# A change to a kernel

A Trainium2 kernel in raw Bass. Each change is traced through the code before it is run; then its result is given, and at the end why.

## The inputs

From the reference program:

~~~python
D_MODEL = 1024
BATCH = 1
SEQ = 128
DEPTH = 2
DEC_BATCH = 1
DEC_SEQ = 1024
PAST_LEN = 128
GRID_W = 64
N_MIXERS = 2
N_HYENA = (DEPTH + 1) // 2
N_SSD = DEPTH // 2
RMS_EPS = 1e-6
HY_SHORT_W = 3
HY_EMB = 33
HY_BANDS = (HY_EMB - 1) // 2
HY_HIDDEN = 64
HY_SHORT_DECAY_FRAC = 0.3
HY_LONG_DECAY_FRAC = 1.5
HY_DECAY_TARGET = 1e-2
HY_MAX_DECAY = math.log(HY_DECAY_TARGET) / HY_SHORT_DECAY_FRAC
HY_MIN_DECAY = math.log(HY_DECAY_TARGET) / HY_LONG_DECAY_FRAC
SSD_D_INNER = 2 * D_MODEL
SSD_HEAD_DIM = 64
SSD_HEADS = SSD_D_INNER // SSD_HEAD_DIM
SSD_GROUPS = 4
SSD_STATE = 128
SSD_CONV_W = 5
SSD_CHUNK = 128
SSD_XBC = SSD_D_INNER + 2 * SSD_GROUPS * SSD_STATE
SSD_IN = SSD_D_INNER + SSD_XBC + 2 * SSD_HEADS
N_EXPERTS = 16
EXPERT_FF = 1024
EC_FACTOR = 2
kernel_name = 'hybrid_hyena_ssd_expert_choice_dit_step'
~~~

The reference program's inputs, by name, type and shape:

~~~text
x_prompt: float32 [1, 128, 1024]
x_sample: float32 [1, 1024, 1024]
state_ssd: float32 [1, 1, 2, 32, 64, 128]
c: float32 [1, 1024]
c_ctx: float32 [1024]
norm_g: float32 [2, 2, 1024]
ada_w: float32 [2, 1024, 6144]
ada_b: float32 [2, 6144]
hy_in_w: float32 [1, 1024, 3072]
hy_in_b: float32 [1, 3072]
hy_short_w: float32 [1, 3, 3072]
hy_short_b: float32 [1, 3072]
hy_f_w1: float32 [1, 33, 64]
hy_f_b1: float32 [1, 64]
hy_f_w2: float32 [1, 64, 64]
hy_f_b2: float32 [1, 64]
hy_f_w3: float32 [1, 64, 2048]
hy_f_freq: float32 [1, 64]
hy_f_bias: float32 [1, 1024]
hy_out_w: float32 [1, 1024, 1024]
ssd_in_w: float32 [1, 1024, 5184]
ssd_conv_w: float32 [1, 5, 3072]
ssd_conv_b: float32 [1, 3072]
ssd_dt_bias: float32 [1, 2, 32]
ssd_A_log: float32 [1, 2, 32]
ssd_D: float32 [1, 32]
ssd_norm_g: float32 [1, 2048]
ssd_out_w: float32 [1, 2048, 1024]
moe_router: float32 [2, 1024, 16]
moe_w_gate: float32 [2, 16, 1024, 1024]
moe_w_up: float32 [2, 16, 1024, 1024]
moe_w_down: float32 [2, 16, 1024, 1024]
final_norm_g: float32 [1024]
~~~

## The kernel

This version passes the check below. Parts that the changes do not touch are left out, as marked.

~~~python
from contextlib import ExitStack
import numpy as np
import concourse.bass as bass
from concourse import mybir
F32 = mybir.dt.float32
F32R = mybir.dt.float32r
U32 = mybir.dt.uint32
ALU = mybir.AluOpType
ACT = mybir.ActivationFunctionType
AX = mybir.AxisListType
P = 128
D = 1024
KD = D // P
TILES = 9
# ... lines 15 to 46 left out
class Chain:
    def __init__(self, eng, sem, base=0):
        self.eng, self.sem, self.base, self.n = eng, sem, base, 0
# ... lines 50 to 53 left out
    def link(self, ins):
        self.eng.wait_ge(self.sem, self.step(ins))
# ... lines 56 to 62 left out
    def sb(self, name, shape, dt=F32):
        return self.ctx.enter_context(self.nc.sbuf_tensor(self.prefix + name, shape, dt))
    def psum(self, name="banks"):
        return self.ctx.enter_context(self.nc.psum_tensor(self.prefix + name, [P, 8, HALF], F32))
    def sem(self, name):
        sem = self.nc.alloc_semaphore(name=self.prefix + name)
        self.sems.append(sem)
        return sem
def phase_modulation(nc, io, keep):
    ada = io["ada_w"].rearrange("l (k p) n -> p l k n", p=P)
    RING = 3
    COLUMNS = 6 * D // HALF
    with ExitStack() as ctx:
# ... lines 76 to 78 left out
        w = m.sb("w", [P, RING, KD, HALF])
# ... lines 80 to 90 left out
        s_w = [m.sem(f"w_in{i}") for i in range(RING)]
# ... lines 92 to 101 left out
        with nc.Block() as block:
            @block.sync
            def _(sp):
                sp.dma_start(cond_rows[0:8, :], io["c_ctx"].rearrange("(k p) -> k p", p=P)).then_inc(s_c, 16)
                sp.dma_start(cond_rows[8:16, :], io["c"][0].rearrange("(k p) -> k p", p=P)).then_inc(s_c, 16)
                filt.load(sp)
                for r in range(RING):
                    sp.dma_start(w[:, r, :, :], ada[:, 0, :, r * HALF:(r + 1) * HALF]).then_inc(s_w[r], 16)
                with sp.Fori(1, COLUMNS // RING) as i:
                    for r in range(RING):
                        sp.wait_ge(s_acc, i * RING + (r - RING + 1))
                        sp.dma_start(w[:, r, :, :], ada[:, 0, :, bass.ds((i * RING + r) * HALF, HALF)]).then_inc(s_w[r], 16)
# ... lines 114 to 131 left out
            def _(pe):
                pe.wait_ge(keep["s_const"], 16)
                pe.wait_ge(s_c, 32)
                pe.transpose(pb[:, 0, 0:16], cond_rows[:, :], keep["ident"][0:16, 0:16]).then_inc(s_ct, 1)
                pe.wait_ge(s_silu, 2)
                for layer in range(2):
                    filt.products(pe, pb, layer)
                    with pe.Fori(layer * COLUMNS // RING // 2, (layer + 1) * COLUMNS // RING // 2) as i:
                        for r in range(RING):
                            pe.wait_ge(s_w[r], i * 16 + 16)
                            pe.wait_ge(s_row, i * RING + (r - RING + 1 if layer else 0))
                            for k in range(KD):
                                ins = pe.matmul(pb[0:2, 1 + r, :], cond_t[:, k, :], w[:, r, k, :],
                                                start=(k == 0), stop=(k == KD - 1))
                            ins.then_inc(s_acc, 1)
                pe.wait_ge(filt.s_arg, 2)
                pe.wait_ge(s_stage, 16 * (len(keep["param_rows"]) + 2))
                for n, cnt in enumerate(keep["param_counts"]):
                    pe.transpose(pb[:, 4 + n // 4, (n % 4) * P:(n % 4) * P + cnt], stage[0:cnt, n, :],
                                 keep["ident"][0:cnt, 0:cnt]).then_inc(s_tr, 1)
                pe.wait_ge(s_back, 32)
                for c in range(2):
                    pe.transpose(pb[:, 6, c * P:c * P + 48], mrows[:, c, :], keep["ident"][0:48, 0:48]).then_inc(s_tr, 1)
            @block.vector
            def _(dve):
                ch = Chain(dve, s_dve)
                ch.link(dve.memset(keep["eps"][:, :], EPS))
                dve.wait_ge(s_bias, 64)
                for layer in range(2):
                    filt.angles(dve, pb, layer)
                    with dve.Fori(layer * COLUMNS // RING // 2, (layer + 1) * COLUMNS // RING // 2) as i:
                        for r in range(RING):
                            dve.wait_ge(s_acc, i * RING + (r + 1))
                            at = bass.ds((i * RING + r) * HALF, HALF)
                            dve.tensor_tensor(rows[:, at], pb[0:2, 1 + r, :], bias[:, at], ALU.add).then_inc(s_row, 1)
                dve.wait_ge(s_row, COLUMNS)
                dve.scalar_tensor_tensor(a_row[:, :], rows[:, 4 * D:5 * D], 1.0, gain[:, :], ALU.add, ALU.mult).then_inc(s_arow, 1)
                dve.wait_ge(s_tr, 6)
                for n, cnt in enumerate(keep["param_counts"]):
                    dve.tensor_copy(keep["prm"][:, n, 0:cnt], pb[:, 4 + n // 4, (n % 4) * P:(n % 4) * P + cnt]
                                    ).then_inc(s_done, 1)
                modulation_columns(dve, keep, 0, pb[:, 6, :], s_done)
def modulation_in(eng, io, layer, bias, gain, s_bias):
    for c in range(2):
        eng.dma_start(bias[c:c + 1, :], io["ada_b"][layer:layer + 1, :]).then_inc(s_bias, 16)
        eng.dma_start(gain[c:c + 1, :], io["norm_g"][layer, 1:2, :]).then_inc(s_bias, 16)
def modulation_out(sp, io, layer, rows, a_row, mrows, s_out, s_back):
    for which, src in ((V_G1, 2), (V_B2, 3), (V_G2, 5)):
        sp.dma_start(io["vec_dram"][layer, :, which, :], rows[:, src * D:(src + 1) * D]).then_inc(s_out, 16)
    sp.dma_start(io["vec_dram"][layer, :, V_A2, :], a_row[:, :]).then_inc(s_out, 16)
    sp.dma_start(io["mod_dram"][layer], rows[:, :]).then_inc(s_out, 16)
    sp.wait_ge(s_out, 5 * 16)
    for c in range(2):
        sp.dma_start(mrows[:, c, :], io["mod_dram"][layer, c].rearrange("(r p) -> r p", p=P)).then_inc(s_back, 16)
def modulation_columns(dve, keep, layer, bank, s_done):
    at = layer * 48
    for c in range(2):
        dve.tensor_copy(keep["mod"][:, c, at:at + 48], bank[:, c * P:c * P + 48]).then_inc(s_done, 1)
    dve.wait_ge(s_done, 2 if layer else 6)
    for c in range(2):
        dve.scalar_tensor_tensor(keep["gain1"][:, layer, c, :], keep["mod"][:, c, at + 8:at + 16], 1.0,
                                 keep["prm"][:, 3, layer * 8:layer * 8 + 8], ALU.add, ALU.mult)
def phase_norm(nc, io, keep, layer):
# ... lines 195 to 211 stand in the diff
        s_xn = m.sem("scaled")
        s_tr = m.sem("transposed")
        s_ea = m.sem("evicted_act")
        s_ed = m.sem("evicted_dve")
        s_hi = m.sem("leading_ready")
        s_lo = m.sem("trailing_ready")
        h_hi, h_lo = keep["hT"]
        def src(t):
            if layer:
                return x_rows[t]
            return io["x_prompt"][0] if t == 0 else io["x_sample"][0, (t - 1) * P:t * P, :]
        def args(t, k):
            c = CTX if t == 0 else LATENT
            return keep["gain1"][:, layer, c, k:k + 1], keep["mod"][:, c, layer * 48 + k:layer * 48 + k + 1]
        with nc.Block() as block:
# ... lines 227 to 262 stand in the diff
                def tile_evict(t):
                    act.wait_ge(s_tr, t + 1)
                    if t >= 2:
                        act.wait_ge(s_lo, t - 1)
                    for k in range(0, 4):
                        gain, shift = args(t, k)
                        act.activation(hf[:, t % 2, k, :], pb[:, 2 * (t % 2) + k // 4, (k % 4) * P:(k % 4 + 1) * P],
                                       ACT.Identity, bias=shift, scale=gain).then_inc(s_ea, 1)
                def tile_lead(t):
                    act.wait_ge(s_ea, 4 * t + 4)
                    act.wait_ge(s_ed, 4 * t + 4)
                    act.activation(h_hi[:, :, t * P:(t + 1) * P], hf[:, t % 2, :, :], ACT.Copy).then_inc(s_hi, 1)
                tile_stats(0)
                for t in range(TILES + 2):
                    if t + 1 < TILES:
                        tile_stats(t + 1)
                    if 1 <= t <= TILES:
                        tile_evict(t - 1)
                    if t >= 2:
                        tile_lead(t - 2)
            @block.tensor
            def _(pe):
                for t in range(TILES):
                    pe.wait_ge(s_xn, t + 1)
                    if t >= 2:
                        pe.wait_ge(s_ea, 4 * (t - 1))
                        pe.wait_ge(s_ed, 4 * (t - 1))
                    for k in range(KD):
                        ins = pe.transpose(pb[:, 2 * (t % 2) + k // 4, (k % 4) * P:(k % 4 + 1) * P],
                                           xn[:, t % 2, k * P:(k + 1) * P], keep["ident"][:, :])
                    ins.then_inc(s_tr, 1)
# ... lines 294 to 303 stand in the diff
                    dve.wait_ge(s_rt, t + 1)
                    dve.reciprocal(st[:, b, 2:3], st[:, b, 1:2]).then_inc(s_rc, 1)
# ... lines 306 to 312 stand in the diff
                        dve.wait_ge(s_lo, t - 1)
                    for k in range(4, KD):
                        gain, shift = args(t, k)
                        dve.tensor_scalar(hf[:, t % 2, k, :], pb[:, 2 * (t % 2) + k // 4, (k % 4) * P:(k % 4 + 1) * P],
                                          gain, shift, ALU.mult, ALU.add).then_inc(s_ed, 1)
                def tile_rest(t):
                    dve.wait_ge(s_hi, t + 1)
                    dve.tensor_tensor(h_lo[:, :, t * P:(t + 1) * P], hf[:, t % 2, :, :],
                                      h_hi[:, :, t * P:(t + 1) * P].bitcast(F32), ALU.subtract).then_inc(s_lo, 1)
                for t in range(TILES + 3):
                    tile_position(t + 1)
                    if t < TILES:
                        tile_scale(t)
                    if t >= 3:
                        tile_rest(t - 3)
                    if 1 <= t <= TILES:
                        tile_evict(t - 1)
def phase_hyena_in(nc, io, keep):
    win = io["hy_in_w"][0].rearrange("(k p) (s j c) -> p k s j c", p=P, s=3, c=P)
    PARTS = (1, 2, 0)
    with ExitStack() as ctx:
        m = Mem(nc, ctx, "hyin_")
        w = m.sb("w", [P, 2, KD, 3, P])
        split = m.sb("w_split", [P, 2, 2, KD, P], F32R)
        pad = m.sb("pad", [P, 2, GAPPED + 2])
        mid = m.sb("mid", [P, 2, GAPPED])
        out = m.sb("out", [P, 3, GAPPED])
        u = m.sb("u", [P, 2, GAPPED])
        u_rows = m.sb("u_rows", [P, 2, TILES, P])
        pb = m.psum()
        s_w = [m.sem(f"w_in{b}") for b in range(2)]
        s_hi = m.sem("w_leading")
        s_lo = m.sem("w_trailing")
        s_mm = m.sem("projected")
        s_zero = m.sem("pads_zero")
        s_ev = m.sem("padded")
        s_mid = m.sem("mid_tap")
        s_cv = m.sem("convolved")
        s_dve = m.sem("dve")
        s_u = m.sem("u_ready")
        s_tr = m.sem("u_transposed")
        s_ur = m.sem("u_rows_ready")
        s_x0 = [m.sem(f"x0_stored{b}") for b in range(2)]
        s_us = [m.sem(f"u_stored{b}") for b in range(2)]
        prm = keep["prm"]
        x0_dram, u_dram = io["x0_dram"], io["u_dram"]
        def bank(b, n):
            return 3 * ((b + n) % 2)
        with nc.Block() as block:
            @block.sync
            def _(sp):
                for b in range(2):
                    for part in PARTS:
                        sp.dma_start(w[:, b, :, part, :], win[:, :, part, b, :]).then_inc(s_w[b], 16)
                with sp.Fori(1, 4) as i:
                    for b in range(2):
                        sp.wait_ge(s_lo, i * 6 - 3 * (1 - b))
                        for part in PARTS:
                            sp.dma_start(w[:, b, :, part, :], win[:, :, part, i * 2 + b, :]).then_inc(s_w[b], 16)
            @block.tensor
            def _(pe):
                def project(b, i):
                    for n in range(3):
# ... lines 376 to 445 left out
            def _(dve):
# ... lines 447 to 457 left out
                def tiles(i, is_last):
                    ch = Chain(dve, s_dve, i * 6)
                    for b in range(2):
                        for n, part in enumerate(PARTS):
# ... lines 462 to 466 left out
                            ch.link(dve.scalar_tensor_tensor(mid[:, pd, :], pad[:, pd, 0:GAPPED], first, mid[:, pd, :],
# ... lines 468 to 504 left out
class Filter:
# ... lines 506 to 521 left out
    def load(self, eng):
        io, s_in = self.io, self.s_in
        eng.dma_start(self.z[:, :], io["zfeat"]).then_inc(s_in, 16)
        eng.dma_start(self.w1[:, :], io["hy_f_w1"][0]).then_inc(s_in, 16)
        eng.dma_start(self.w2[:, :], io["hy_f_w2"][0]).then_inc(s_in, 16)
        for n, name in enumerate(("hy_f_b1", "hy_f_b2", "hy_f_freq")):
            eng.dma_start(self.col[:, n:n + 1], io[name].rearrange("a h -> h a")).then_inc(s_in, 16)
# ... lines 529 to 539 left out
    def angles(self, dve, pb, layer):
        ch = Chain(dve, self.s_dve, layer * (2 + len(self.pieces) + 4))
        arg, turns, col = self.arg, self.turns, self.col
        if layer == 0:
            dve.wait_ge(self.s_in, 96)
            for n in range(2):
                ch.link(dve.tensor_tensor(col[:, 3 + n:4 + n], col[:, n:n + 1], col[:, 2:3], ALU.mult))
        else:
            dve.wait_ge(self.s_sin, 1)
        for n, (at, width) in enumerate(self.pieces):
            dve.wait_ge(self.s_mm, layer * len(self.pieces) + n + 1)
            last = ch.step(dve.tensor_scalar(arg[:, at:at + width], pb[0:HY_HID, self.BANKS[n], 0:width], col[:, 2:3],
                                             col[:, 3 + layer:4 + layer], ALU.mult, ALU.add))
        dve.wait_ge(self.s_dve, last)
        ch.link(dve.tensor_scalar(turns[:, :], arg[:, :], 1 / (2 * np.pi), ROUND, ALU.mult, ALU.add))
        ch.link(dve.tensor_scalar(turns[:, :], turns[:, :], ROUND, None, ALU.subtract))
        ch.link(dve.scalar_tensor_tensor(arg[:, :], turns[:, :], -TWO_PI_HI, arg[:, :], ALU.mult, ALU.add))
        ch.link(dve.scalar_tensor_tensor(arg[:, :], turns[:, :], -TWO_PI_LO, arg[:, :], ALU.mult, ALU.add))
# ... lines 558 to 565 left out
def phase_long_conv(nc, io, keep):
    FW = 2 * 256 + 9 * 256
    with ExitStack() as ctx:
# ... lines 569 to 612 left out
        DVE_STEPS = 19 + 9 + BLOCKS * 5 + 4 + CT_HALF * 15
# ... lines 614 to 617 left out
        with nc.Block() as block:
# ... lines 619 to 733 left out
            def _(dve):
                tt_ = dve.tensor_tensor
                with dve.Fori(0, 2) as h:
                    ch = Chain(dve, s_dve, h * DVE_STEPS)
                    step, link = ch.step, ch.link
                    def done():
                        dve.wait_ge(s_dve, ch.base + ch.n)
# ... lines 741 to 854 left out
                    assert ch.n == DVE_STEPS, ch.n
def phase_hyena_out(nc, io, keep):
    x_rows = io["x_dram"].rearrange("(t p) d -> t p d", p=P)
    with ExitStack() as ctx:
# ... lines 859 to 862 left out
        xr = m.sb("x", [P, 3, D])
# ... lines 864 to 868 left out
        s_x = [m.sem(f"x_in{b}") for b in range(3)]
# ... lines 870 to 872 left out
        s_st = [m.sem(f"x_stored{b}") for b in range(3)]
        with nc.Block() as block:
            @block.sync
            def _(sp):
# ... lines 877 to 884 left out
                for t in range(TILES):
                    b = t % 3
                    if t >= 3:
                        sp.wait_ge(s_st[b], 16 * (t // 3))
                    sp.dma_start(xr[:, b, :], x_rows[t]).then_inc(s_x[b], 16)
            @block.scalar
            def _(act):
# ... lines 892 to 895 left out
                for t in range(TILES):
                    act.wait_ge(s_sum, t + 1)
                    act.dma_start(x_rows[t], xr[:, t % 3, :]).then_inc(s_st[t % 3], 16)
                for b in range(3):
                    act.wait_ge(s_st[b], 48)
# ... lines 901 to 914 left out
            def _(dve):
                dve.wait_ge(s_gate, 32)
                for t in range(TILES):
# ... lines 918 to 920 left out
                    dve.wait_ge(s_x[t % 3], 16 * (t // 3 + 1))
                    dve.wait_ge(s_t, t + 1)
                    dve.tensor_tensor(xr[:, t % 3, :], xr[:, t % 3, :], t1[:, t % 2, :], ALU.add).then_inc(s_sum, 1)
PIECES = 6
# ... lines 925 to 928 left out
class NextModulation:
    COLUMNS = 6 * D // HALF
    def __init__(self, m, io, keep, pb):
# ... lines 932 to 937 left out
        self.s_bias = m.sem("mod_bias_in")
        self.s_w = [m.sem(f"mod_w_in{j}") for j in range(PIECES)]
        self.s_acc = m.sem("mod_piece_summed")
        self.s_sb = m.sem("mod_piece_in_sbuf")
        self.s_row = m.sem("mod_piece_in_rows")
        self.s_arow = m.sem("mod_gain_ready")
        self.s_out = m.sem("mod_in_dram")
        self.s_back = m.sem("mod_rows_back")
        self.s_tr = m.sem("mod_transposed")
        self.s_done = m.sem("mod_columns_kept")
    def bank(self, n):
        return 3 if n >= TILES // 2 and n % 2 else 7
    def load(self, sp, n):
        ada = self.io["ada_w"].rearrange("l (k p) n -> p l k n", p=P)
        sp.dma_start(self.keep["ring"][:, n % PIECES, :, :], ada[:, 1, :, n * HALF:(n + 1) * HALF]
                     ).then_inc(self.s_w[n % PIECES], 16)
    def load_first(self, sp):
        self.load(sp, 0)
        modulation_in(sp, self.io, 1, self.rows, self.gain, self.s_bias)
    def load_rest(self, sp):
        for n in range(PIECES, self.COLUMNS):
            sp.wait_ge(self.s_acc, n - PIECES + 1)
            self.load(sp, n)
    def product(self, pe, n):
        pe.wait_ge(self.s_w[n % PIECES], 16 * (n // PIECES + 1))
        before = n - 1 if self.bank(n) == self.bank(n - 1) else n - 2
        if n and before >= 0:
            pe.wait_ge(self.s_sb, before + 1)
        for k in range(KD):
            ins = pe.matmul(self.pb[0:2, self.bank(n), :], self.keep["cond_t"][:, k, :], self.keep["ring"][:, n % PIECES, k, :],
                            start=(k == 0), stop=(k == KD - 1))
        ins.then_inc(self.s_acc, 1)
    def fetch_piece(self, act, n):
        act.wait_ge(self.s_acc, n + 1)
        if n >= 2:
            act.wait_ge(self.s_row, n - 1)
        act.activation(self.product_[:, n % 2, :], self.pb[0:2, self.bank(n), :], ACT.Copy).then_inc(self.s_sb, 1)
    def keep_piece(self, pool, n):
        if n == 0:
            pool.wait_ge(self.s_bias, 64)
        pool.wait_ge(self.s_sb, n + 1)
        at = slice(n * HALF, (n + 1) * HALF)
        pool.tensor_tensor(self.rows[:, at], self.product_[:, n % 2, :], self.rows[:, at], ALU.add).then_inc(self.s_row, 1)
    def gains(self, pool):
        pool.wait_ge(self.s_row, self.COLUMNS)
        pool.tensor_tensor(self.a_row[:, :], self.rows[:, 4 * D:5 * D], self.gain[:, :], ALU.mult).then_inc(self.s_arow, 1)
        pool.wait_ge(self.s_arow, 1)
        pool.tensor_tensor(self.a_row[:, :], self.a_row[:, :], self.gain[:, :], ALU.add).then_inc(self.s_arow, 1)
    def out(self, sp):
        sp.wait_ge(self.s_row, self.COLUMNS)
        sp.wait_ge(self.s_arow, 2)
        modulation_out(sp, self.io, 1, self.rows, self.a_row, self.mrows, self.s_out, self.s_back)
    def turn(self, pe):
        pe.wait_ge(self.s_back, 32)
        for c in range(2):
            pe.transpose(self.pb[:, 1, c * P:c * P + 48], self.mrows[:, c, :], self.keep["ident"][0:48, 0:48]
                         ).then_inc(self.s_tr, 1)
    def columns(self, dve):
        dve.wait_ge(self.s_tr, 2)
        modulation_columns(dve, self.keep, 1, self.pb[:, 1, :], self.s_done)
def phase_route(nc, io, keep, layer):
    x_rows = io["x_dram"].rearrange("(t p) d -> t p d", p=P)
# ... lines 1000 to 1006 stand in the diff
        vec = m.sb("vec", [P, 2, 2, D])
        wr = m.sb("router", [P, KD, EXPERTS])
        st = m.sb("stats", [P, 2, 8])
        ex = m.sb("ex", [P, 2, EXPERTS])
        aff = m.sb("aff", [P, 2, EXPERTS])
        cur = m.sb("cur", [EXPERTS, 2, TOK])
        vals = m.sb("vals", [EXPERTS, CAP_LAT + CAP_CTX])
        idx = m.sb("idx", [EXPERTS, CAP_LAT + CAP_CTX], U32)
        idxf = m.sb("idxf", [EXPERTS, CAP_LAT + CAP_CTX])
# ... lines 1016 to 1022 stand in the diff
        s_h = m.sem("h_ready")
        s_hs = [m.sem(f"h_stored{b}") for b in range(2)]
        s_tr = m.sem("h_transposed")
        s_ht = m.sem("ht_ready")
        s_lg = m.sem("logits")
        s_mx = m.sem("max_ready")
        s_ex = m.sem("exp_ready")
        s_af = m.sem("affinity")
        s_at = m.sem("affinity_transposed")
        s_ct = m.sem("affinity_kept")
        s_top = m.sem("slots_chosen")
        s_it = m.sem("slots_transposed")
        with nc.Block() as block:
            @block.sync
            def _(sp):
                for t in range(2):
                    sp.dma_start(xr[:, t, :], x_rows[t]).then_inc(s_x[t], 16)
                sp.dma_start(wr[:, :, :], io["moe_router"][layer].rearrange("(k p) e -> p k e", p=P)).then_inc(s_vec, 16)
                for c in range(2):
                    for n, which in enumerate((V_A2, V_B2)):
                        sp.dma_start(vec[:, c, n, :], io["vec_dram"][layer, c, which:which + 1, :].partition_broadcast(P)
                                     ).then_inc(s_vec, 16)
# ... lines 1045 to 1054 stand in the diff
                    if nxt:
                        sp.wait_ge(nxt.s_acc, PIECES + j + 1)
                    sp.dma_start(keep["ring"][:, j, :, :], expert_piece(io, layer, j, 0)).then_inc(keep["s_ring"][j], 16)
                if nxt:
                    nxt.out(sp)
                for b in range(2):
                    sp.wait_ge(s_hs[b], 16 * (5 - b))
            @block.gpsimd
            def _(pool):
                for t in range(TILES):
                    pool.wait_ge(s_h, t + 1)
                    pool.dma_start(h_rows[t], hr[:, t % 2, :]).then_inc(s_hs[t % 2], 16)
                    if nxt and t % 2:
                        nxt.keep_piece(pool, t // 2)
                if nxt:
                    for n in range(TILES // 2, nxt.COLUMNS):
                        nxt.keep_piece(pool, n)
                    nxt.gains(pool)
            @block.scalar
# ... lines 1074 to 1085 stand in the diff
                def turned(t):
                    act.wait_ge(s_tr, t + 1)
                    if t >= 2:
                        act.wait_ge(s_lg, t - 1)
                    act.activation(ht[:, t % 2, :, :].rearrange("p (a k) c -> p a (k c)", a=2),
                                   pb[:, 2 * (t % 2):2 * (t % 2) + 2, :], ACT.Copy).then_inc(s_ht, 1)
                def exps(t):
                    b = t % 2
                    act.wait_ge(s_mx, t + 1)
                    act.activation(ex[:, b, :], pb[:, 4 + b, 0:EXPERTS], ACT.Exp, bias=st[:, b, 3:4],
                                   accum_out=st[:, b, 4:5]).then_inc(s_ex, 1)
                stats(0)
                for t in range(TILES + 2):
                    if t + 1 < TILES:
                        stats(t + 1)
                    if 1 <= t <= TILES:
                        turned(t - 1)
                    if t >= 2:
                        exps(t - 2)
                    if nxt and t % 2 and t >= 3:
                        nxt.fetch_piece(act, t // 2 - 1)
                if nxt:
                    for n in range(TILES // 2, nxt.COLUMNS):
                        nxt.fetch_piece(act, n)
            @block.tensor
            def _(pe):
                pe.wait_ge(s_vec, 80)
                def logits(t):
                    b = t % 2
                    pe.wait_ge(s_ht, t + 1)
                    if t >= 2:
                        pe.wait_ge(s_ex, t - 1)
                    for k in range(KD):
                        ins = pe.matmul(pb[:, 4 + b, 0:EXPERTS], ht[:, b, k, :], wr[:, k, :],
                                        start=(k == 0), stop=(k == KD - 1))
                    ins.then_inc(s_lg, 1)
                def affinities(t):
                    b = t % 2
                    pe.wait_ge(s_af, t + 1)
                    if t >= 1:
                        pe.wait_ge(s_ct, t)
                    pe.transpose(pb[0:EXPERTS, 6, 0:P], aff[:, b, :], keep["ident"][:, :]).then_inc(s_at, 1)
                for t in range(TILES + 2):
                    if t < TILES:
                        pe.wait_ge(s_h, t + 1)
                        if t >= 2:
                            pe.wait_ge(s_ht, t - 1)
                        for k in range(KD):
                            ins = pe.transpose(pb[:, 2 * (t % 2) + k // 4, (k % 4) * P:(k % 4 + 1) * P],
                                               hr[:, t % 2, k * P:(k + 1) * P], keep["ident"][:, :])
                        ins.then_inc(s_tr, 1)
                    if 1 <= t <= TILES:
                        logits(t - 1)
                    if t >= 2:
                        affinities(t - 2)
                    if nxt and t % 2 and t < TILES:
                        nxt.product(pe, t // 2)
                if nxt:
                    pe.wait_ge(s_ht, TILES)
                    for n in range(TILES // 2, nxt.COLUMNS):
                        nxt.product(pe, n)
                pe.wait_ge(s_top, 1)
                pe.transpose(pb[:, 0, 0:EXPERTS], vals[:, 0:P], keep["ident"][0:EXPERTS, 0:EXPERTS])
                pe.transpose(pb[:, 0, 16:16 + EXPERTS], idxf[:, 0:P], keep["ident"][0:EXPERTS, 0:EXPERTS])
                pe.transpose(pb[0:CAP_CTX, 0, 32:32 + EXPERTS], vals[:, P:], keep["ident"][0:EXPERTS, 0:EXPERTS])
                pe.transpose(pb[0:CAP_CTX, 0, 48:48 + EXPERTS], idxf[:, P:], keep["ident"][0:EXPERTS, 0:EXPERTS]
                             ).then_inc(s_it, 1)
                if nxt:
                    nxt.turn(pe)
            @block.vector
            def _(dve):
                ch = Chain(dve, s_dve)
                dve.wait_ge(s_vec, 80)
                def rows(t):
                    b, c = t % 2, CTX if t == 0 else LATENT
                    dve.wait_ge(s_rt, t + 1)
                    ch.link(dve.reciprocal(st[:, b, 2:3], st[:, b, 1:2]))
# ... lines 1163 to 1169 stand in the diff
                    b = t % 2
                    dve.wait_ge(s_lg, t + 1)
                    dve.tensor_reduce(st[:, b, 3:4], pb[:, 4 + b, 0:EXPERTS], AX.X, ALU.max, negate=True).then_inc(s_mx, 1)
                def soft(t):
                    b = t % 2
                    dve.wait_ge(s_ex, t + 1)
                    ch.link(dve.reciprocal(st[:, b, 5:6], st[:, b, 4:5]))
                    if t >= 2:
                        dve.wait_ge(s_at, t - 1)
                    dve.tensor_scalar(aff[:, b, :], ex[:, b, :], st[:, b, 5:6], None, ALU.mult).then_inc(s_af, 1)
                def kept(t):
                    dve.wait_ge(s_at, t + 1)
                    dve.tensor_copy(cur[:, 0, t * P:(t + 1) * P], pb[0:EXPERTS, 6, 0:P]).then_inc(s_ct, 1)
                rows(0)
                for t in range(TILES + 2):
                    if t + 1 < TILES:
                        rows(t + 1)
                    if 1 <= t <= TILES:
                        top(t - 1)
                    if t >= 2:
                        soft(t - 2)
                        kept(t - 2)
                dve.wait_ge(s_ct, TILES)
                for at, width, first, cap in ((CTX_ROWS, LAT, 0, CAP_LAT), (0, CTX_ROWS, CAP_LAT, CAP_CTX)):
                    for r in range(cap // 8):
                        now, then = cur[:, r % 2, at:at + width], cur[:, 1 - r % 2, at:at + width]
                        eight = slice(first + 8 * r, first + 8 * r + 8)
                        ch.link(dve.max(vals[:, eight], now))
                        ch.step(dve.max_index(idx[:, eight], vals[:, eight], now))
                        ch.link(dve.match_replace(then, vals[:, eight], now, -1.0))
                dve.tensor_copy(idxf[:, :], idx[:, :]).then_inc(s_top, 1)
                dve.memset(keep["idx_lat"][:, EXPERTS:], 0)
                dve.memset(keep["idx_ctx"][:, EXPERTS:], 0)
                dve.wait_ge(s_it, 1)
                dve.tensor_copy(keep["gate_lat"][:, :], pb[:, 0, 0:EXPERTS])
                dve.tensor_scalar(keep["idx_lat"][:, 0:EXPERTS], pb[:, 0, 16:16 + EXPERTS], float(CTX_ROWS), None, ALU.add)
                dve.tensor_copy(keep["gate_ctx"][:, :], pb[0:CAP_CTX, 0, 32:32 + EXPERTS])
                dve.tensor_copy(keep["idx_ctx"][:, 0:EXPERTS], pb[0:CAP_CTX, 0, 48:48 + EXPERTS])
                if nxt:
                    nxt.columns(dve)
def phase_experts(nc, io, keep, layer):
    with ExitStack() as ctx:
        m = Mem(nc, ctx, f"moe{layer}_")
        xe = m.sb("xe", [P, D])
        xc = m.sb("xc", [CAP_CTX, D])
        xt = m.sb("xt", [P, KD, SLOTS])
        sg = m.sb("sg", [P, 2, SLOTS])
        hid = m.sb("hid", [P, KD, SLOTS])
        yt = m.sb("yt", [P, KD, SLOTS])
        yr = m.sb("yr", [P, D])
        yc = m.sb("yc", [CAP_CTX, D])
        g2 = m.sb("g2", [P, 2, D])
        pb = m.psum()
        ring = keep["ring"]
        s_ring = keep["s_ring"]
        s_g2 = m.sem("gates_in")
        s_xe = m.sem("rows_gathered")
        s_tx = m.sem("rows_transposed")
        s_xt = m.sem("xt_ready")
        s_gu = m.sem("gate_up_done")
        s_sg = m.sem("silu_ready")
        s_hid = m.sem("hidden_ready")
        s_dn = m.sem("down_done")
# ... lines 1233 to 1237 left out
        with nc.Block() as block:
            @block.sync
            def _(sp):
# ... lines 1241 to 1243 left out
                with sp.Fori(1, EXPERTS) as e:
                    for j in range(PIECES):
# ... lines 1246 to 1362 left out
def mixture(nc, io, keep, layer):
    with ExitStack() as ctx:
        m = Mem(nc, ctx, f"mix{layer}_")
        keep["ring"] = m.sb("ring", [P, PIECES, KD, HALF])
        keep["s_ring"] = [m.sem(f"weights_in{j}") for j in range(PIECES)]
# ... lines 1368 to 1376 left out
def phase_ssd_in(nc, io, keep):
# ... lines 1378 to 1380 left out
    with ExitStack() as ctx:
# ... lines 1382 to 1410 left out
        s_st = [m.sem(f"stored{b}") for b in range(2)]
# ... lines 1412 to 1418 left out
        with nc.Block() as block:
# ... lines 1420 to 1469 left out
            def _(act):
                ch = Chain(act, s_act)
# ... lines 1472 to 1489 left out
                ch.step(act.activation(hcol[:, 2:3], hcol[:, 1:2], ACT.Exp))
# ... lines 1491 to 1494 left out
                ch.link(act.activation(S(1), S(0), ACT.Abs))
                ch.link(act.activation(S(2), S(1), ACT.Exp, scale=-1.0))
                act.wait_ge(s_dve, 1)
                ch.step(act.activation(S(3), S(4), ACT.Ln))
                act.wait_ge(s_zero, 6)
                def z_tile(b, n, i):
                    q = PER * b + n
                    act.wait_ge(s_mm, i * 8 + (q + 1))
                    act.wait_ge(s_st[q % 2], i * 64 + 16 * (q // 2))
# ... lines 1504 to 1524 left out
                def silu(b, n, i):
                    q = PER * b + n
                    act.wait_ge(s_cv, i * 8 + (q - 15))
                    act.wait_ge(s_st[q % 2], i * 128 + (32 * (q // 2) - 256 + 128))
# ... lines 1529 to 1550 left out
            def _(dve):
                ch = Chain(dve, s_dve)
# ... lines 1553 to 1569 left out
                ch.link(dve.tensor_scalar(S(4), S(2), 1.0, None, ALU.add))
                ch.link(dve.tensor_scalar(S(1), S(4), -1.0, 1e-30, ALU.add, ALU.max))
                ch.link(dve.reciprocal(S(5), S(1)))
                dve.wait_ge(s_act, 4)
                ch.link(dve.tensor_tensor(S(5), S(5), S(3), ALU.mult))
                ch.link(dve.tensor_tensor(S(5), S(5), S(2), ALU.mult))
                ch.link(dve.scalar_tensor_tensor(S(4), S(4), 1.0, S(2), ALU.is_equal, ALU.mult))
                ch.link(dve.tensor_tensor(S(5), S(5), S(4), ALU.add))
                ch.link(dve.scalar_tensor_tensor(S(0), S(0), 0.0, S(5), ALU.max, ALU.add))
                ch.link(dve.tensor_scalar(S(1), S(0), hcol[:, 2:3], -1.0, ALU.mult, ALU.mult))
# ... lines 1580 to 1614 left out
            def _(pool):
                with pool.Fori(0, 2) as i:
                    for q in range(8):
                        pool.wait_ge(s_ev, i * 8 + (q + 1))
                        pool.dma_start(io["z_dram"][:, :, i * 8 + q, :].rearrange("t p c -> p t c"),
                                       out[:, q % 2, 0:TOK].rearrange("p (t c) -> p t c", c=P)).then_inc(s_st[q % 2], 16)
                with pool.Fori(0, 3) as i:
                    for q in range(8):
                        pool.wait_ge(s_si, i * 8 + (q + 1))
                        pool.dma_start(io["xbc_dram"][0, :, i * 8 + q, :], out[:, q % 2, 0:P]).then_inc(s_st[q % 2], 16)
                        pool.dma_start(io["xbc_dram"][1:, :, i * 8 + q, :].rearrange("t p c -> p t c"),
                                       out[:, q % 2, LAT_AT:].rearrange("p (t c) -> p t c", c=P)).then_inc(s_st[q % 2], 16)
                for b in range(2):
                    pool.wait_ge(s_st[b], 8 * 16 + 12 * 32)
# ... lines 1629 to 1634 left out
def phase_states(nc, io, keep):
    XB = 20 * P
    with ExitStack() as ctx:
# ... lines 1638 to 1660 left out
        s_st = [m.sem(f"state_stored{b}") for b in range(2)]
        s_out = m.sem("ctx_stored")
        state, rates, ident = keep["state"], keep["rates"], keep["ident"]
        with nc.Block() as block:
# ... lines 1665 to 1754 left out
            def _(dve):
# ... lines 1756 to 1764 left out
                with dve.Fori(0, 4) as i:
                    for b in range(2):
# ... lines 1767 to 1781 left out
                        dve.wait_ge(s_st[1 - b], i * 16 + 16 * b)
# ... lines 1783 to 1790 left out
            def _(pool):
                pool.wait_ge(s_ik, 8)
                with pool.Fori(0, 4) as i:
                    for b in range(2):
                        pool.wait_ge(s_new, i * 8 + 4 * b)
                        pool.dma_start(io["sb_dram"][(8 - b) + i * -2], sb_[:, b, :]).then_inc(s_st[b], 16)
                for b in range(2):
                    pool.wait_ge(s_st[b], 4 * 16)
def phase_scan(nc, io, keep):
    x_rows = io["x_dram"].rearrange("(t p) d -> t p d", p=P)
    with ExitStack() as ctx:
# ... lines 1802 to 1806 left out
        xr = m.sb("x", [P, D])
# ... lines 1808 to 1821 left out
        st = m.sb("stats", [P, 2])
# ... lines 1823 to 1830 left out
        s_x = m.sem("x_in")
# ... lines 1832 to 1852 left out
        s_sq = m.sem("squared")
# ... lines 1854 to 1859 left out
        s_st = m.sem("x_stored")
# ... lines 1861 to 1865 left out
        with nc.Block() as block:
            @block.sync
            def _(sp):
                for c in range(2):
                    sp.dma_start(xbc[:, c, :, :], io["xbc_dram"][c]).then_inc(s_c[c], 16)
                    if c == 0:
# ... lines 1872 to 1877 left out
                        sp.dma_start(xr[:, :], x_rows[0]).then_inc(s_x, 16)
                for t in range(TILES):
# ... lines 1880 to 1886 left out
                    sp.dma_start(x_rows[t], xr[:, :]).then_inc(s_st, 16)
                    sp.wait_ge(s_st, t * 16 + 16)
                    if t < LAST_TILE:
                        sp.dma_start(xr[:, :], x_rows[t + 1]).then_inc(s_x, 16)
# ... lines 1891 to 1998 left out
            def _(act):
# ... lines 2000 to 2016 left out
                def square(t):
                    act.wait_ge(s_zg, t + 1)
                    act.wait_ge(s_yt, t * 4 + 4)
                    act.activation(sq, yc[:, :, :], ACT.Square).then_inc(s_sq, 1)
                def root(t):
                    act.wait_ge(s_ss, t + 1)
                    act.activation(st[:, 0:1], pb[:, 5, 0:1], ACT.Sqrt, bias=keep["eps"][:, 0:1], scale=1.0 / INNER
# ... lines 2024 to 2080 left out
            def _(dve):
# ... lines 2082 to 2129 left out
                def gating(bt, t):
                    for q in range(4):
                        dve.wait_ge(s_yt, t * 4 + (q + 1))
                        if q == 0:
                            dve.wait_ge(s_pj, t)
                            dve.wait_ge(s_sq, t)
# ... lines 2136 to 2142 left out
                def reduce(t):
                    dve.wait_ge(s_sq, t + 1)
                    dve.wait_ge(s_ss, t)
                    dve.tensor_reduce(red[:, :], sq.rearrange("p a c -> p c a"), AX.X, ALU.add).then_inc(s_red, 1)
                def residual(t, cond):
# ... lines 2148 to 2150 left out
                    dve.reciprocal(st[:, 1:2], st[:, 0:1]).then_inc(s_rcp, 1)
                    dve.wait_ge(s_rcp, t + 1)
                    dve.wait_ge(s_pj, t + 1)
                    dve.wait_ge(s_x, t * 16 + 16)
                    dve.scalar_tensor_tensor(tmp[:, :, :].rearrange("p a c -> p (a c)"), pb[:, 6:8, :].rearrange("p a c -> p (a c)"),
                                             st[:, 1:2], gate[:, cond, :], ALU.mult, ALU.mult).then_inc(s_pe, 1)
                    dve.wait_ge(s_pe, t + 1)
                    dve.tensor_tensor(xr[:, :], xr[:, :], tmp[:, :, :].rearrange("p a c -> p (a c)"), ALU.add).then_inc(s_sum, 1)
# ... lines 2159 to 2195 left out
def phase_final(nc, io, keep):
    x_rows = io["x_dram"].rearrange("(t p) d -> t p d", p=P)
    with ExitStack() as ctx:
# ... lines 2199 to 2202 left out
        st = m.sb("stats", [P, TILES, 3])
        s_x = [m.sem(f"x_in{t}") for t in range(TILES)]
        s_g = m.sem("gain_in")
        s_sq = m.sem("squared")
# ... lines 2207 to 2210 left out
        with nc.Block() as block:
            @block.sync
            def _(sp):
                sp.dma_start(x[:, 0, :], x_rows[0]).then_inc(s_x[0], 16)
                sp.dma_start(g[:, :], io["final_norm_g"].rearrange("(a d) -> a d", a=1).partition_broadcast(P)).then_inc(s_g, 16)
                for t in range(1, TILES):
                    sp.dma_start(x[:, t, :], x_rows[t]).then_inc(s_x[t], 16)
# ... lines 2218 to 2223 left out
            def _(act):
                for t in range(TILES):
                    act.wait_ge(s_x[t], 16)
                    act.activation(squares[:, t, :], x[:, t, :], ACT.Square, accum_out=st[:, t, 0:1]).then_inc(s_sq, 1)
                    act.wait_ge(s_sq, t + 1)
                    act.activation(st[:, t, 1:2], st[:, t, 0:1], ACT.Sqrt, bias=keep["eps"][:, 0:1], scale=1.0 / D
                                   ).then_inc(s_root, 1)
            @block.vector
            def _(dve):
                dve.wait_ge(s_g, 16)
                for t in range(TILES):
                    dve.wait_ge(s_root, t + 1)
                    dve.reciprocal(st[:, t, 2:3], st[:, t, 1:2]).then_inc(s_rcp, 1)
                    dve.wait_ge(s_rcp, t + 1)
                    dve.scalar_tensor_tensor(x[:, t, :], x[:, t, :], st[:, t, 2:3], g[:, :], ALU.mult, ALU.mult
# ... lines 2239 to 2299 left out
def shape_constants():
# ... lines 2301 to 2307 left out
    pos = np.concatenate([np.sin(er), np.cos(er), np.sin(ec), np.cos(ec)], -1)
# ... lines 2309 to 2340 left out
    return {"tri": f32(tri.reshape(P, -1)), "pos": f32(pos), "zfeat": f32(zfeat), "negt": f32(negt), "deltas": f32(deltas),
# ... lines 2342 to 2366 left out
~~~

## The check

Each version is built for the chip and then run in the instruction-level simulator with its race detector on. The run must end, and the outputs must be finite and agree with the reference within bounds. A version can fail by a data race, a semaphore race, a deadlock, NaN or inf, wrong values, a read of memory that it has not written, or a refusal by the build. The simulator fills memory that was never written with NaN and refuses most reads of bytes that still belong to an earlier tile.

## Change 1, to the kernel above

~~~diff
--- before.py
+++ after.py
@@ -195,17 +195,18 @@
     x_rows = io["x_dram"].rearrange("(t p) d -> t p d", p=P)
     with ExitStack() as ctx:
         m = Mem(nc, ctx, f"norm{layer}_")
-        xr = m.sb("x", [P, 2, D])
-        pos = m.sb("pos", [P, 2, D])
+        RING = 4
+        xr = m.sb("x", [P, RING, D])
+        pos = m.sb("pos", [P, RING, D])
         xn = m.sb("xn", [P, 2, D])
         junk = m.sb("junk", [P, D])
         hf = m.sb("h", [P, 2, KD, P])
         st = m.sb("stats", [P, 2, 3])
         pb = m.psum()
-        s_x = [m.sem(f"x_in{b}") for b in range(2)]
-        s_pos = [m.sem(f"pos_in{b}") for b in range(2)]
+        s_x = [m.sem(f"x_in{b}") for b in range(RING)]
+        s_pos = [m.sem(f"pos_in{b}") for b in range(RING)]
         s_add = m.sem("x_added")
-        s_st = [m.sem(f"x_stored{b}") for b in range(2)]
+        s_st = [m.sem(f"x_stored{b}") for b in range(RING)]
         s_sq = m.sem("squared")
         s_rt = m.sem("root")
         s_rc = m.sem("reciprocal")
@@ -227,36 +228,36 @@
             @block.sync
             def _(sp):
                 for t in range(TILES):
-                    b, u = t % 2, t // 2
-                    if t >= 2:
-                        sp.wait_ge(s_xn, t - 1)
+                    b, u = t % RING, t // RING
+                    if t >= RING:
+                        sp.wait_ge(s_xn, t - RING + 1)
                         if not layer:
                             sp.wait_ge(s_st[b], 16 * u)
                     sp.dma_start(xr[:, b, :], src(t)).then_inc(s_x[b], 16)
                     if not layer and t:
                         sp.dma_start(pos[:, b, :], io["pos"][(t - 1) * P:t * P, :]).then_inc(s_pos[b], 16)
                 if not layer:
-                    for b in range(2):
-                        sp.wait_ge(s_st[b], 16 * (5 - b))
+                    for b in range(RING):
+                        sp.wait_ge(s_st[b], 16 * len(range(b, TILES, RING)))
             @block.gpsimd
             def _(pool):
                 if not layer:
                     for t in range(TILES):
                         pool.wait_ge(s_x[0], 16) if t == 0 else pool.wait_ge(s_add, t)
-                        pool.dma_start(x_rows[t], xr[:, t % 2, :]).then_inc(s_st[t % 2], 16)
+                        pool.dma_start(x_rows[t], xr[:, t % RING, :]).then_inc(s_st[t % RING], 16)
             @block.scalar
             def _(act):
                 def tile_stats(t):
                     b = t % 2
                     if layer or t == 0:
-                        act.wait_ge(s_x[b], 16 * (t // 2 + 1))
+                        act.wait_ge(s_x[t % RING], 16 * (t // RING + 1))
                     else:
                         act.wait_ge(s_add, t)
                     if t:
                         act.wait_ge(s_sq, t)
                     if t >= 2:
                         act.wait_ge(s_rc, t - 1)
-                    act.activation(junk[:, :], xr[:, b, :], ACT.Square, accum_out=st[:, b, 0:1]).then_inc(s_sq, 1)
+                    act.activation(junk[:, :], xr[:, t % RING, :], ACT.Square, accum_out=st[:, b, 0:1]).then_inc(s_sq, 1)
                     act.wait_ge(s_sq, t + 1)
                     act.activation(st[:, b, 1:2], st[:, b, 0:1], ACT.Sqrt, bias=keep["eps"][:, 0:1], scale=1.0 / D
                                    ).then_inc(s_rt, 1)
@@ -294,10 +295,10 @@
             @block.vector
             def _(dve):
                 def tile_position(t):
-                    b = t % 2
+                    b = t % RING
                     if not layer and 0 < t < TILES:
-                        dve.wait_ge(s_x[b], 16 * (t // 2 + 1))
-                        dve.wait_ge(s_pos[b], 16 * ((t + 1) // 2))
+                        dve.wait_ge(s_x[b], 16 * (t // RING + 1))
+                        dve.wait_ge(s_pos[b], 16 * (t // RING + (1 if b else 0)))
                         dve.tensor_tensor(xr[:, b, :], xr[:, b, :], pos[:, b, :], ALU.add).then_inc(s_add, 1)
                 def tile_scale(t):
                     b = t % 2
@@ -306,7 +307,7 @@
                     dve.wait_ge(s_rc, t + 1)
                     if t >= 2:
                         dve.wait_ge(s_tr, t - 1)
-                    dve.tensor_scalar(xn[:, b, :], xr[:, b, :], st[:, b, 2:3], None, ALU.mult).then_inc(s_xn, 1)
+                    dve.tensor_scalar(xn[:, b, :], xr[:, t % RING, :], st[:, b, 2:3], None, ALU.mult).then_inc(s_xn, 1)
                 def tile_evict(t):
                     dve.wait_ge(s_tr, t + 1)
                     if t >= 2:
@@ -1000,7 +1001,8 @@
     h_rows = io["h_dram"].rearrange("(t p) d -> t p d", p=P)
     with ExitStack() as ctx:
         m = Mem(nc, ctx, f"route{layer}_")
-        xr = m.sb("x", [P, 2, D])
+        RING = 3
+        xr = m.sb("x", [P, RING, D])
         hr = m.sb("h", [P, 2, D])
         junk = m.sb("junk", [P, D])
         ht = m.sb("ht", [P, 2, KD, P])
@@ -1016,7 +1018,7 @@
         pb = m.psum()
         nxt = None if layer else NextModulation(m, io, keep, pb)
         s_vec = m.sem("vectors_in")
-        s_x = [m.sem(f"x_in{b}") for b in range(2)]
+        s_x = [m.sem(f"x_in{b}") for b in range(RING)]
         s_sq = m.sem("squared")
         s_rt = m.sem("root")
         s_dve = m.sem("dve")
@@ -1045,10 +1047,13 @@
                 if nxt:
                     nxt.load_first(sp)
                 for t in range(2, TILES):
-                    sp.wait_ge(s_h, t - 1)
-                    sp.dma_start(xr[:, t % 2, :], x_rows[t]).then_inc(s_x[t % 2], 16)
-                    if nxt and t <= PIECES:
-                        nxt.load(sp, t - 1)
+                    if t >= RING:
+                        sp.wait_ge(s_h, t - RING + 1)
+                    sp.dma_start(xr[:, t % RING, :], x_rows[t]).then_inc(s_x[t % RING], 16)
+                    if nxt and 3 <= t < PIECES + 2:
+                        nxt.load(sp, t - 2)
+                if nxt:
+                    nxt.load(sp, PIECES - 1)
                 if nxt:
                     nxt.load_rest(sp)
                 for j in range(PIECES):
@@ -1074,12 +1079,12 @@
             def _(act):
                 def stats(t):
                     b = t % 2
-                    act.wait_ge(s_x[b], 16 * (t // 2 + 1))
+                    act.wait_ge(s_x[t % RING], 16 * (t // RING + 1))
                     if t:
                         act.wait_ge(s_sq, t)
                     if t >= 2:
                         act.wait_ge(s_h, t - 1)
-                    act.activation(junk[:, :], xr[:, b, :], ACT.Square, accum_out=st[:, b, 0:1]).then_inc(s_sq, 1)
+                    act.activation(junk[:, :], xr[:, t % RING, :], ACT.Square, accum_out=st[:, b, 0:1]).then_inc(s_sq, 1)
                     act.wait_ge(s_sq, t + 1)
                     act.activation(st[:, b, 1:2], st[:, b, 0:1], ACT.Sqrt, bias=keep["eps"][:, 0:1], scale=1.0 / D
                                    ).then_inc(s_rt, 1)
@@ -1163,7 +1168,7 @@
                     if t >= 2:
                         dve.wait_ge(s_hs[b], 16 * (t // 2))
                         dve.wait_ge(s_tr, t - 1)
-                    ch.link(dve.scalar_tensor_tensor(hr[:, b, :], xr[:, b, :], st[:, b, 2:3], vec[:, c, 0, :],
+                    ch.link(dve.scalar_tensor_tensor(hr[:, b, :], xr[:, t % RING, :], st[:, b, 2:3], vec[:, c, 0, :],
                                                      ALU.mult, ALU.mult))
                     dve.tensor_tensor(hr[:, b, :], hr[:, b, :], vec[:, c, 1, :], ALU.add).then_inc(s_h, 1)
                 def top(t):
~~~

### Trace

1. Inventory, in diff order.
 - Norm allocations: `RING = 4`; `xr` and `pos` become `[P, 4, D]`; `s_x`, `s_pos`, `s_st` become four semaphores each.
 - Norm sync: slot `t % 4`, use `t // 4`, reuse gate `s_xn >= t - 3`, `s_st[b] >= 16*u`, new closing waits.
 - Norm gpsimd: the store reads slot `t % 4` and increments `s_st[t % 4]`.
 - Norm scalar: waits on `s_x[t % 4]`, squares slot `t % 4`; `st` stays on `t % 2`.
 - Norm vector: `tile_position` uses slot `t % 4` with a new `s_pos` count; `tile_scale` reads `xr` slot `t % 4`.
 - Route allocations: `RING = 3`; `xr` is `[P, 3, D]`; three `s_x`.
 - Route sync: new gate on `s_h`, `nxt.load(sp, t - 2)` under `3 <= t < PIECES + 2`, and an added `nxt.load(sp, PIECES - 1)`.
 - Route scalar and vector: `xr` slot `t % 3`; `st` and `hr` stay on two slots.

2. Norm slot reuse. Tiles 0 to 3 load without a gate. At t=4, b=0, u=1, the waits are `s_xn >= 1` and, in layer 0, `s_st[0] >= 16`, which is the store of tile 0. At t=8 they are `s_xn >= 5` and `s_st[0] >= 32`, the stores of tiles 0 and 4. Could the Square of tile t-4 still be reading? `tile_scale` waits `s_rt >= t + 1`, which follows that Square, and then increments `s_xn`. The reader of `pos` finished before that too, because the Square waits on `s_add`. All readers of both buffers are covered.

3. Norm counts. `s_x[0]`: tiles 0, 4, 8 wait for 16, 32, 48. `s_pos[0]`: tile 0 loads no position, so tiles 4 and 8 are its first and second loads, and `16 * (t // RING + 0)` gives 16 and 32. `s_pos[1]`: tiles 1 and 5 give 16 and 32; slot 3 gives the same for tiles 3 and 7. Each later load on one semaphore is gated by work that consumed the earlier one. Closing waits are 48, 32, 32, 32, matching 3, 2, 2, 2 stores. The counts agree.

4. Norm deadlock question. `tile_position(t + 1)` comes before `tile_scale(t)` on the vector engine. Load t+1 needs `s_xn >= t - 2`, so scales 0 to t-3, already issued. The store it also needs follows `s_add`, produced earlier on the same queue, or for tile 0 `s_x[0]`. There is no cycle.

5. Space in norm. `xr` and `pos` grow by 16 KiB together; the printed phase buffers are 16+16+8+4+8 KiB plus small ones, 52 KiB. Other kept buffers are allocated in omitted lines, so the complete total cannot be formed; nothing printed comes near 208 KiB.

6. Space in route, layer 0. Ring 98304, `xr` 12288, `hr` 8192, `junk` 4096, `ht` 8192, `vec` 16384, `cur` 9216, the three slot arrays 1728 and the small ones about 832 bytes give 159232. The next-modulation buffers, as their uses imply, add rows 24576, product 4096, gain 4096, `a_row` 4096 and `mrows` 1024, for 197120. Against about 212,800 bytes, about 15,700 remain for kept tiles such as the identity and parameters, whose allocations are left out. The growth is 4096 bytes; no refusal can be shown from the printed lines.

7. Route `xr`. The first loop fills slots 0 and 1; t=2 fills slot 2 with no gate, a fresh slot. At t=3 the gate is `s_h >= 1`: tile 0's `scalar_tensor_tensor`, the last reader of slot 0, was linked before the instruction that increments `s_h`. At t=8 the gate is `s_h >= 6`, and slot 2's tile 5 is done. Counts on `s_x[t % 3]` are 16, 32, 48. `st` column 0 is still guarded by `s_h >= t - 1`. This part is ordered.

8. Route weight pieces. `PIECES = 6`, `TILES = 9`. `load_first` loads piece 0. The old condition `t <= PIECES` loaded pieces 1 to 5 at t=2 to 6. In the new loop, `3 <= t < 8` holds for t=3, 4, 5, 6, 7, and `t - 2` gives 1, 2, 3, 4, 5. All five pieces are then loaded within the loop. Does the added `nxt.load(sp, PIECES - 1)` bring something new? It is piece 5 again: same source columns, same `ring[:, 5]`, and another 16 on `s_w[5]`.

9. Is the second load of piece 5 ordered after the first? Between them sync executes only, at t=8, `sp.wait_ge(s_h, 6)` and an `xr` load. `s_h` comes from the vector engine and does not depend on `s_w[5]`. The Trainium skill's DMA page says that two DMAs through one engine or queue are not ordered in completion, and that only the completion semaphore orders them. So two writes to the same 16 KiB per partition are unordered.

10. The reader. `product(pe, 5)` waits `s_w[5] >= 16`, runs after the tile loop, and multiplies from `ring[:, 5]`. The value 16 can be made by the first load, and the second load may still be writing while the matmuls read. Nothing orders that read against the second write. The repeated bytes are equal, which does not remove the overlap.

11. Later effects. `load_rest` loads piece 11 into slot 5 after `s_acc >= 6`, again without waiting for the duplicate. `product(pe, 11)` waits for 32, a count that the two copies of piece 5 reach alone. It may therefore multiply stale piece-5 weights, giving wrong columns of the layer-1 modulation, and it reads while load 11 writes. The expert load into `ring[:, 5]` afterwards waits `s_acc >= 12`, which is no help.

12. Ranking. The duplicate load is issued in every run of layer 0, where `nxt` exists. The unordered write over the same ring slot is met when the second load is issued, before PE reaches the wait of `product(5)` and well before piece 11. A semaphore race on `s_w[5]` is the near alternative, with wrong values behind it. The norm changes appear sound. The forecast is a data race on `ring[:, 5]`.

Verdict before the run: it fails with a data race (chance of passing: 4 in 100).

### Result

The version failed with a data race.

~~~text
RaceCondition: Single-core race (core 0)
WRITE(mix0_ring) without proper synchronization with prior op WRITE(mix0_ring) that updates route0_mod_w_in5 to 16, but this WRITE only waited on route0_mod_w_in5 >= 0 since its last clear or decrement (124 increments before that are not counted). Both are SDMA packets (numbered per (queue, engine) ring, over the whole run, in the order their producers registered them): prior is packets on HWDGE queue of SP (qSPDynamicHW) engines 0,1,2,3,4,5,6,7,8,9,10,11,12,13,14,15 (#141 on engine 0); current is packets on HWDGE queue of SP (qSPDynamicHW) engines 0,1,2,3,4,5,6,7,8,9,10,11,12,13,14,15 (#143 o [cut]
Prior Instruction I-3437 :  SP DMACopy out=[dt.float32@mix0_ring_set+20480:[[24576, 128], [512, 8], [1, 512]]] in=[dt.float32@in_ada_w_set+6294016:[[6144, 128], [786432, 8], [1, 512]]] queue=qSPDynamicHW mode=Copy oob_is_err=True cce_op=AluOpType.bypass single_packet=False ant_dge_precooked=True  update:S[route0_mod_w_in5]+=16
Current Instruction I-3440 :  SP DMACopy out=[dt.float32@mix0_ring_set+20480:[[24576, 128], [512, 8], [1, 512]]] in=[dt.float32@in_ada_w_set+6294016:[[6144, 128], [786432, 8], [1, 512]]] queue=qSPDynamicHW mode=Copy oob_is_err=True cce_op=AluOpType.bypass single_packet=False ant_dge_precooked=True  update:S[route0_mod_w_in5]+=16
~~~

## Trying a fix

Steps 8 and 9 found this: I-3437 and I-3440 both write `mix0_ring` at offset 20480 = 5 * 4096, piece 5, and the current write waited only on `route0_mod_w_in5 >= 0`. The message is cut. The loop already supplies pieces 1 to 5, so the added trailing load must go.

~~~diff
--- before.py
+++ after.py
@@ -1053,6 +1053,4 @@
                     if nxt and 3 <= t < PIECES + 2:
                         nxt.load(sp, t - 2)
-                if nxt:
-                    nxt.load(sp, PIECES - 1)
                 if nxt:
                     nxt.load_rest(sp)
~~~

Pieces 0 to 5 are now loaded once each, so `s_w[5]` reaches 16 for piece 5 and 32 only with piece 11, as `product` counts. Piece n is loaded at t = n + 2 behind `s_h >= n`, the same gate as before the change, so no new cycle appears. No space is added. The remaining risk is a fault in layer 1 or a left-out line; the printed ring counts of both phases agree, so it weighs little. Chance of passing: 94 in 100.

The patched version passed the check.

The pass confirms that the trailing call was the fault, and it shows no second one behind it; the patched version was not run on a chip. The patch cures the fault and adds no order. It gives up only the added call: both rings and the shifted loads stay, and each of pieces 1 to 5 keeps the `s_h` count it waited for before the change. No other printed place repeats a load.

## Why change 1 failed

The rule is the one that step 9 takes from the Trainium skill's "DMA: Bandwidth & Descriptors": a shared queue does not order two DMA writes; the second has to be ordered after the first one's completion, for example by a wait of the issuing engine on its semaphore or on one that a reader raises after waiting on it, as `load_rest` does through `s_acc`. Before the change, `t <= PIECES` loaded pieces 1 to 5 once each.

A chip could compute wrong values (not run): although the repeated bytes are equal, `product(pe, 11)` may read the slot before piece 11 has landed.

The trace in hindsight. Steps 8 and 9 decided it: the loop's pieces recounted as 1 to 5, then no wait on `s_w[5]` between the two loads. Step 12 named the pair that the message reports.

The further faults of steps 10 and 11, the wait for 16 in `product(5)` that does not cover the second load and the wait for 32 met by two copies of piece 5, follow from the printed lines but were not run as failures; the patched version has neither, since it has no second load. It keeps the four-slot norm ring and the three-slot route ring, which agrees with steps 2 to 4 and 7. Step 6 took the next-modulation shapes from their uses and left the kept tiles open; the passing build settles that the space suffices.

To carry over. When a prefetch loop's bounds and index are shifted and a tail load is added after it, list the piece numbers the loop now issues and check that the tail does not repeat one. A repeated load is an unordered write where no wait between the two follows the first one's completion, as the wait on `s_h` here does not, and it also advances the semaphore count that a later piece's reader relies on.
